# A change to a kernel

A Trainium2 kernel in raw Bass. Each change is traced through the code before it is run; then its result is given, and at the end why.

## The inputs

From the reference program:

~~~python
D_MODEL = 1024
BATCH = 1
SEQ = 256
DEPTH = 2
D_RNN = D_MODEL
N_LRU_BLOCKS = 8
LRU_BLOCK = D_RNN // N_LRU_BLOCKS
CONV_WIDTH = 4
CONV_PAD_LEFT = 1
LRU_C = 8.0
HEAD_DIM = 64
HEADS_PER_GROUP = 4
WINDOWS = (128, 512, 2048)
DILATIONS = (1, 4, 16)
N_GROUPS = len(WINDOWS)
N_ATT_HEADS = N_GROUPS * HEADS_PER_GROUP
ATT_WIDTH = N_ATT_HEADS * HEAD_DIM
ATT_OUT = HEADS_PER_GROUP * HEAD_DIM
ROT_DIM = HEAD_DIM // 4
ROPE_THETA = 500000.0
BAND_BLOCK = 64
N_BRANCHES = 2
IN_WIDTH = 2 * D_RNN + 3 * ATT_WIDTH + N_BRANCHES * D_MODEL
D_FF = 2816
N_EXPERTS = 8
TOP_K = 2
D_EXPERT = 3584
N_DENSE = (DEPTH + 1) // 2
N_MOE = DEPTH // 2
RMS_EPS = 1e-6
kernel_name = "hybrid_rglru_dilated_attn_moe_encoder"
_drawn_inputs = setup_inputs
def setup_inputs(seed: int = 0) -> dict:
    key = jax.random.key(seed)
    ks = jax.random.split(key, 24)
    f32 = jnp.float32
    def nrm(k, shape, fan_in):
        return jax.random.normal(k, shape, f32) * (fan_in ** -0.5)
    u = jax.random.uniform(ks[10], (DEPTH, 2, D_RNN), f32, 0.9, 0.999)
    a0 = u ** (1.0 / LRU_C)
    lru_lambda = jnp.log(a0) - jnp.log1p(-a0)
    return {
        "x": jax.random.normal(ks[0], (BATCH, SEQ, D_MODEL), f32),
        "norm_mix_g": 1.0 + 0.02 * jax.random.normal(ks[1], (DEPTH, D_MODEL), f32),
        "w_in": nrm(ks[2], (DEPTH, D_MODEL, IN_WIDTH), D_MODEL),
        "conv_w": nrm(ks[3], (DEPTH, CONV_WIDTH, D_RNN), CONV_WIDTH),
        "conv_b": 0.02 * jax.random.normal(ks[4], (DEPTH, D_RNN), f32),
        "w_rgate": nrm(ks[5], (DEPTH, 2, N_LRU_BLOCKS, LRU_BLOCK, LRU_BLOCK), LRU_BLOCK),
        "b_rgate": 0.02 * jax.random.normal(ks[6], (DEPTH, 2, D_RNN), f32),
        "w_igate": nrm(ks[7], (DEPTH, 2, N_LRU_BLOCKS, LRU_BLOCK, LRU_BLOCK), LRU_BLOCK),
        "b_igate": 0.02 * jax.random.normal(ks[8], (DEPTH, 2, D_RNN), f32),
        "lru_lambda": lru_lambda,
        "w_proj_lru": nrm(ks[11], (DEPTH, D_RNN, D_MODEL), D_RNN),
        "w_proj_att": nrm(ks[12], (DEPTH, ATT_OUT, D_MODEL), ATT_OUT),
        "w_out": nrm(ks[13], (DEPTH, D_MODEL, D_MODEL), D_MODEL),
        "norm_ffn_g": 1.0 + 0.02 * jax.random.normal(ks[14], (DEPTH, D_MODEL), f32),
        "w_dense_gate": nrm(ks[15], (N_DENSE, D_MODEL, D_FF), D_MODEL),
        "w_dense_up": nrm(ks[16], (N_DENSE, D_MODEL, D_FF), D_MODEL),
        "w_dense_down": nrm(ks[17], (N_DENSE, D_FF, D_MODEL), D_FF),
        "w_router": nrm(ks[18], (N_MOE, D_MODEL, N_EXPERTS), D_MODEL),
        "w_exp_gate": nrm(ks[19], (N_MOE, N_EXPERTS, D_MODEL, D_EXPERT), D_MODEL),
        "w_exp_up": nrm(ks[20], (N_MOE, N_EXPERTS, D_MODEL, D_EXPERT), D_MODEL),
        "w_exp_down": nrm(ks[21], (N_MOE, N_EXPERTS, D_EXPERT, D_MODEL), D_EXPERT),
        "final_norm_g": 1.0 + 0.02 * jax.random.normal(ks[22], (D_MODEL,), f32),
    }
def setup_inputs(seed=0):
    import zlib
    import numpy as np
    out = dict(_drawn_inputs(seed))
    spreads = {}
    factors = {'b_rgate': 3.326, 'b_igate': 2.945, 'final_norm_g': 2.824}
    for name, (base, spread) in spreads.items():
        noise = np.random.default_rng([zlib.crc32(name.encode()), seed]).standard_normal(out[name].shape)
        drawn = base * np.exp(spread * noise) if base else spread * noise
        out[name] = __import__('jax').numpy.asarray(drawn.astype(out[name].dtype))
    for name, factor in factors.items():
        out[name] = (out[name] * factor).astype(out[name].dtype)
    return out
~~~

## The kernel

This version passes the check below. Parts that the changes do not touch are left out, as marked.

~~~python
# ... lines 1 to 3 stand in the diff
from concourse import mybir
F32 = mybir.dt.float32
F32R = mybir.dt.float32r
I32 = mybir.dt.int32
ALU = mybir.AluOpType
ACT = mybir.ActivationFunctionType
AX = mybir.AxisListType
P = 128
D = 1024
KT = D // P
T = 256
TB = T // P
DEPTH = 2
CB = 512
# ... lines 18 to 25 left out
F_DENSE, F_EXP, EXPERTS = 2816, 3584, 8
# ... lines 27 to 29 left out
PART = 2048
HALF = PART // 2
R = 6
# ... lines 33 to 40 left out
DSTEPS = F_DENSE // CB
STRIP = 32
GROUPS_E = 3
CAP = STRIP * GROUPS_E
LANES = P // STRIP
UNITS_E = 2
LANE_W = F_EXP // (UNITS_E * LANES)
UNIT_W = LANES * LANE_W
UNIT_TILES = LANE_W // STRIP
UNIT_PARTS = 2 * KT
def dense_order():
    out = []
    for c in range(DSTEPS + 1):
        kind, parts = ("n", 2) if c < DSTEPS else ("h", 1)
        step = [((w, c), kind, i) for w in ("gate", "up") for i in range(parts)]
        out += sorted(step, key=lambda part: part[2]) if c == 0 else step
        if c:
# ... lines 58 to 75 stand in the diff
        steps.extend([("xg", k, n), ("sq", k, n)])
    norm_half(0, 0)
    steps.append(("tn", 0, 0))
    norm_half(0, 1)
    for L in range(DEPTH):
# ... lines 81 to 147 left out
        if L == 0:
# ... lines 149 to 157 left out
            for j, (name, kind, i) in enumerate(order):
# ... lines 159 to 168 left out
                ended = kind != "n" or name[0] == "down" or i == 1
# ... lines 170 to 179 left out
def tables():
# ... lines 181 to 201 left out
    turn, n = {}, 0
    highs, h = {}, 0
    count = {"tn": 2, "tx": 2, "ty": 2, "tq": 1, "ap": 2, "av": 1, "tm": 2, "th": 2}
    for s in STEPS:
        if s[0] in count:
            turn[s] = n
# ... lines 208 to 210 left out
            highs[s] = h
# ... lines 212 to 218 stand in the diff
    loads = [(STATIC_PARTS + R - 1 - i) // R for i in range(R)] + [0] * (WIDE - R)
    place, value = [], []
    for m in range(EXPERTS * E_PARTS):
        p = (STATIC_PARTS + m) % R if m < R else m if m < WIDE else place[m - WIDE]
# ... lines 223 to 226 left out
PLACE, LANDED_AT, LOADS = wide_ring()
# ... lines 228 to 240 left out
def build(nc, stream, e_in, e_down, gates_w, x_in, norms, consts_in, vecs_in, out, tokens, table):
    with ExitStack() as ctx:
        def keep(name, shape, dt=F32, into=ctx):
            return into.enter_context(nc.sbuf_tensor(name, shape, dt))
        def sem(name):
            return ctx.enter_context(nc.semaphore(name))
        keep("front", [P, 480])
        with ExitStack() as m:
            wide = keep("wide", [P, WIDE, PART], into=m)
        raw = keep("raw", [P, R, PART])
# ... lines 251 to 256 stand in the diff
        gain = keep("gain", [P, D])
        const = keep("const", [P, C_END])
        vec = keep("vec", [P, V_END])
        NC = DEPTH * 2 * KT
# ... lines 261 to 265 left out
        with ExitStack() as m:
            sm = keep("sm", [P, 2, 2, KEYS], into=m)
            pt = [keep(f"pt{i}", [P, KEYS // P, P], into=m) for i in range(2)]
            att_hi = keep("att_hi", [P, 2, T], F32R, m)
# ... lines 270 to 275 stand in the diff
            qk = keep("qk", [P, TB, QK], into=arena)
            v = keep("v", [P, TB, VW], into=arena)
            gy = keep("gy", [P, KT, T], into=arena)
            with ExitStack() as m:
# ... lines 280 to 294 left out
        with ExitStack() as m:
            hid = [keep(f"hid{i}", [P, TB, CB], into=m) for i in range(2)]
            hidT = keep("hidT", [P, 4, T], into=m)
            hT_hi = [keep(f"hT_hi{i}", [P, 4, T], F32R, m) for i in range(2)]
# ... lines 299 to 308 stand in the diff
            y_end = keep("y_end", [P, CB], into=m)
            sel = keep("sel", [P, TB, CAP], into=m)
            selT = keep("selT", [P, T], F32R, m)
# ... lines 312 to 332 left out
            y_rows = keep("y_rows", [P, D], into=m)
# ... lines 334 to 344 stand in the diff
        band = const[:, C_MASK:C_COS].rearrange("p (b k) -> p b k", b=TB)
# ... lines 346 to 369 left out
        landed = [sem(f"part_landed{i}") for i in range(WIDE)]
# ... lines 371 to 373 left out
        used = sem("halves_used")
# ... lines 375 to 419 left out
        e_silu = sem("expert_silu")
        hid_turned = sem("hidden_turned_by_vector")
        hid_low = sem("hidden_remainder")
        e_hid = sem("expert_hidden")
# ... lines 424 to 429 stand in the diff
        rows_landed = sem("expert_rows_landed")
        g_turned = sem("expert_rows_turned")
# ... lines 432 to 437 stand in the diff
        summed = sem("output_added")
        row_act = sem("output_rows_scalar_steps")
        row_dve = sem("output_rows_vector_steps")
        row_blank = sem("output_rows_blank")
        row_stored = sem("output_rows_stored")
# ... lines 443 to 451 left out
        def product_done(eng, key):
            eng.wait_ge(used, LAST_HALF[key])
# ... lines 454 to 457 left out
        def split_hi(act, h):
# ... lines 459 to 461 left out
            elif h % 2 == 0 or h == 1:
                act.wait_ge(landed[part % R], 16 * (part // R + 1))
# ... lines 464 to 489 left out
        def xslice(n):
            return slice(n * CB, (n + 1) * CB)
# ... lines 492 to 502 left out
        U0 = N_HALF
        E_LAST = EXPERTS * E_PARTS
# ... lines 505 to 512 left out
        FETCHES = [0, EXPERTS - 1, 2 * EXPERTS - 1]
# ... lines 514 to 518 left out
        def is_last(pas, e):
            return pas == 0 and type(e) is int and e == EXPERTS - 1
        def outputs_from(pas):
# ... lines 522 to 527 stand in the diff
                eng.wait_ge(landed[PLACE[m]], LANDED_AT[m])
            else:
                p = i % SLOW
                eng.wait_ge(landed[p], 16 * (LOADS[p] + (pas - 1) * E_LAST // SLOW + i // SLOW + 1)
                            + e * (16 * E_PARTS // SLOW))
# ... lines 533 to 538 left out
        def _(sp):
            def load(slot_, part):
                sp.dma_start(raw[:, slot_, :], stream[part, :, :]).then_inc(landed[slot_], 16)
# ... lines 542 to 545 left out
            sp.dma_start(raw[:, 0, 0:HALF], stream[0, :, 0:HALF]).then_inc(first_landed, 16)
            sp.dma_start(raw[:, 0, HALF:PART], stream[0, :, HALF:PART]).then_inc(landed[0], 16)
# ... lines 548 to 550 left out
            with sp.Fori(1, STATIC_PARTS // R) as j:
                for i in range(R):
                    sp.wait_ge(lo_ready, 2 * R * j + 2 * (i + 1) - 2 * R)
# ... lines 554 to 579 left out
            with sp.If(n > CAP):
                for pas in (1, 2):
                    for i in range(SLOW):
                        sp.wait_ge(used, U0 + pas * E_LAST)
                        load_expert(raw, i, i, 0)
                    expert_loads(U0 + pas * E_LAST)
            for b in range(TB):
                for n in range(2):
                    sp.wait_ge(done, 2 * b + n + 1)
                    sp.dma_start(out[b * P:(b + 1) * P, xslice(n)], xn[:, b, xslice(n)]).then_inc(out_sem, 16)
            sp.wait_ge(out_sem, 16 * 2 * TB)
        @block.gpsimd
        def _(pool):
            def load_gain(k):
                pool.dma_start(gain[:, :], norms[k:k + 1, :].to_broadcast([P, D])).then_inc(s_gain, 16)
            pool.wait_ge(landed[R - 1], 16)
# ... lines 596 to 604 left out
                    pool.dma_start(wg[:, :, :, :, :].rearrange("p a b n d -> p (a b n d)"),
                                   gates_w[1, :, :]).then_inc(s_wg, 16)
# ... lines 607 to 614 stand in the diff
            nc.gpsimd.memset(y_rows[:, :], 0.0).then_inc(row_blank, 1)
            pool.wait_ge(row_blank, 1)
            pool.dma_start(table[0:1, :], y_rows[0:1, :]).then_inc(row_stored, 16)
            pool.wait_ge(stored, 16)
            def fetch(n, e):
                pool.wait_ge(index_ready, n + 1 + e)
                nc.gpsimd.indirect_dma_start(fetched[0:CAP, :], None, tokens,
                                             bass.IndirectOffsetOnAxis(ap=index[0:CAP, 0:1], axis=0)).then_inc(rows_landed, 16)
            for e in range(EXPERTS - 1):
# ... lines 624 to 631 stand in the diff
            for k in range(2):
                for b in range(TB):
                    nc.gpsimd.indirect_dma_start(picked[:, 2 * b + k, :], None, table,
                                                 bass.IndirectOffsetOnAxis(ap=pick_i[:, k, b:b + 1], axis=0)
                                                 ).then_inc(pick_landed[2 * b + k], 16)
# ... lines 637 to 642 stand in the diff
                        fetch(FETCHES[pas], e)
        @block.scalar
        def _(act):
# ... lines 646 to 649 left out
            def turn_high(dst, src, idx):
                bank_full(act, idx)
                nc.scalar.activation(dst, src, ACT.Copy).then_inc(turn_hi, 1)
# ... lines 653 to 666 left out
            for s in STEPS:
# ... lines 668 to 694 left out
                elif kind == "evac":
# ... lines 696 to 701 left out
                    if what in ("x", "y", "qkv"):
# ... lines 703 to 707 left out
                        if what != "qkv":
                            dst = xn[:, 0, xslice(n)]
                        else:
                            w = CB if n < 4 else VW - CB
                            dst = qk[:, 0, xslice(n)] if n < 3 else v[:, 0, (n - 3) * CB:(n - 3) * CB + w]
                        nc.scalar.activation(dst, acc(p, 0)[:, 0:w], ACT.Copy,
                                             scale=rstd[:, 0:1]).then_inc(pair_free[p], 1)
                    elif what in ("g0", "g1"):
# ... lines 716 to 721 left out
                        for b in range(TB):
                            dst = qk[:, b, xslice(n)] if what == "g1" else sg0[:, b, xslice(n)]
# ... lines 724 to 828 left out
                elif kind == "tc":
# ... lines 830 to 833 left out
                    nc.scalar.activation(hT_hi[c % 2][:, :, :], hidT[:, :, :], ACT.Copy).then_inc(turn_hi, 1)
# ... lines 835 to 850 left out
            def experts(pas):
                u0 = U0 + pas * E_LAST
                y0 = outputs_from(pas)
                q0 = pas * EXPERTS * UNITS_E
                def gathered():
                    if pas:
# ... lines 857 to 866 stand in the diff
                    nc.scalar.activation(yt[2 * STRIP:CAP, :], turn[0][CAP:P, :], ACT.Copy).then_inc(y_act, 1)
                    act.wait_ge(y_dve, 3 * y0 + 2 + e * 3)
# ... lines 869 to 880 stand in the diff
                        act.wait_ge(route_ready, 1)
                        most_reg.append(act.value_load(most_i[0:1, 0:1], min_val=0, max_val=T))
                    if pas:
                        output(e)
# ... lines 885 to 894 stand in the diff
                act.wait_ge(ms_ready, 2 * DEPTH + b + 1)
                nc.scalar.activation(sd[:, b:b + 1], ms[:, b:b + 1], ACT.Sqrt).then_inc(sd_ready, 1)
            def ends(pas, between=False):
# ... lines 898 to 901 left out
                else:
                    act.wait_ge(used, U0 + (pas + 1) * E_LAST)
                nc.scalar.activation(yt[2 * STRIP:CAP, :], turn[0][CAP:P, :], ACT.Copy).then_inc(y_act, 1)
                act.wait_ge(used, U0 + (pas + 1) * E_LAST)
                nc.scalar.activation(yt[0:2 * STRIP, :], turn[1][2 * STRIP:P, :], ACT.Copy).then_inc(y_act, 3)
# ... lines 907 to 924 left out
        def _(pe):
# ... lines 926 to 929 left out
            def gemm(key, part, hh, s_hi, s_lo, highs=0, banks=(), low=0):
# ... lines 931 to 943 left out
                for k in range(kts):
                    kt = k if kind == "s" else (part * 2 + hh) * kts + k
# ... lines 946 to 985 left out
            for s in STEPS:
# ... lines 987 to 1094 left out
                elif kind == "ap":
                    _, L, w = s
                    for q in range(2):
                        pe.wait_ge(p_scaled, UNITS * L + 2 * w + q + 1)
                        t_ = turn_bank(TURN[s] + q)
# ... lines 1100 to 1103 left out
                elif kind == "av":
# ... lines 1105 to 1109 left out
                    t_ = turn_bank(idx)
# ... lines 1111 to 1116 left out
                elif kind == "tm":
                    _, L, j = s
                    pe.wait_ge(merged, 2 * L + j + 1)
                    for b in range(TB):
                        idx = TURN[s] + b
                        t_ = turn_bank(idx)
                        for k in range(4):
                            kt = 4 * j + k
# ... lines 1125 to 1129 left out
                elif kind == "th":
# ... lines 1131 to 1133 left out
                    for b in range(TB):
                        idx = TURN[s] + b
                        t_ = turn_bank(idx)
# ... lines 1137 to 1148 left out
            both = mask[:, :, :].rearrange("p b e -> p (b e)")
# ... lines 1150 to 1156 left out
            def gather(j):
                for k in range(4):
                    kt = 4 * j + k
# ... lines 1160 to 1169 left out
            def strip(s_):
                return slice(STRIP * s_, STRIP * (s_ + 1))
            def experts(pas):
                c0, y0 = ROUNDS[pas], outputs_from(pas)
                q0 = pas * EXPERTS * UNITS_E
# ... lines 1175 to 1181 left out
                    pe.wait_ge(xs_ready, TB * (j + 1))
                    gather(j)
# ... lines 1184 to 1189 stand in the diff
                                if m == 0:
                                    outputs_ready(e)
                                    pe.wait_ge(selT_ready, pas * EXPERTS + 3 + e)
                                if m >= 2:
# ... lines 1194 to 1205 stand in the diff
                                pe.wait_ge(g_ready, 2 * (pas + 1))
                                if not is_first(pas, e):
# ... lines 1208 to 1213 stand in the diff
                                                           w_[:, r * LANE_W:(r + 1) * LANE_W],
                                                           start=kt == 0, stop=kt == KT - 1)
                        else:
# ... lines 1217 to 1229 stand in the diff
                                for s_, (w_c, t_) in enumerate(((n0, 0), (n0, 1), (n0, 2), (n1, 2))):
                                    ins = nc.tensor.matmul(turn[0][strip(s_), :], h_[:, c * CAP + STRIP * t_:
                                                                                     c * CAP + STRIP * (t_ + 1)], w_c,
                                                           start=first and c == 0, stop=last and c == 1)
# ... lines 1234 to 1238 left out
                            for w_, h_, first, last in put_off:
# ... lines 1240 to 1245 left out
                                if put_off[-1][1] is not h_:
                                    ins.then_inc(used, 1)
                            put_off = []
                        ins.then_inc(used, 1)
                ya, yd = 4 * (y0 + EXPERTS), 3 * (y0 + EXPERTS)
                pe.wait_ge(selT_ready, pas * EXPERTS + EXPERTS + 3)
# ... lines 1252 to 1266 left out
        def _(dve):
# ... lines 1268 to 1659 left out
            def experts(pas):
                y0 = outputs_from(pas)
                q0 = pas * EXPERTS * UNITS_E
                t0 = turns_from(pas)
                def output(e):
# ... lines 1665 to 1668 left out
                    half = yt[0:2 * STRIP, :]
# ... lines 1670 to 1676 left out
                def find_picks():
                    ok, val, hit, sh = (code[:, i, :, :] for i in range(4))
                    first, rest, s_first, s_rest = (pick[:, i, :] for i in range(4))
# ... lines 1680 to 1700 left out
                def add_picked():
                    for k in range(2):
                        for b in range(TB):
# ... lines 1704 to 1706 left out
                            nc.vector.scalar_tensor_tensor(
# ... lines 1708 to 1713 stand in the diff
                        for r in range(P // STRIP):
                            lanes = slice(STRIP * r, STRIP * (r + 1))
                            nc.vector.transpose(
                                rows[STRIP * j:STRIP * (j + 1), :].rearrange("p (b t) -> p b t", b=TB)[:, :, lanes],
                                sel[lanes, :, STRIP * j:STRIP * (j + 1)]).then_inc(rows_turned, 1)
                if pas:
                    dve.wait_ge(index_ready, FETCHES[pas])
                    select(slice(1, 2))
                turn_selection(c0 + 1, 0)
                dve.wait_ge(number_s, TB)
                for e in each_expert(dve, pas):
# ... lines 1725 to 1733 stand in the diff
                            add_output(t0 + m + 1 + e * E_TURNS, m // 2, m % 2, turn[m % 2][:, :],
                                       column(e))
                    dve.wait_ge(rows_turned, TURNED_G * (c0 + 1) + e * TURNED_G)
                    dve.wait_ge(selT_ready, 3)
                    nc.vector.tensor_copy(selT[0:CAP, :], rows[0:CAP, :]).then_inc(selT_ready, 1)
                    if not is_last(pas, e):
                        dve.wait_ge(g_full, 2 * (pas + 1))
                        select(column(e + 2))
                        dve.wait_ge(selT_ready, pas * EXPERTS + 4 + e)
# ... lines 1743 to 1746 left out
                        dve.wait_ge(index_s, 2 * FETCHES[pas] + 1 + e * 2)
                        nc.vector.tensor_reduce(row_sum[0:CAP, :], weighed[0:CAP, :], AX.X,
                                                ALU.add).then_inc(index_s, 1)
                        dve.wait_ge(index_s, 2 * FETCHES[pas] + 2 + e * 2)
# ... lines 1751 to 1754 left out
                    for u in range(UNITS_E):
                        if is_last(pas, e) and u == UNITS_E - 1:
                            add_picked()
# ... lines 1758 to 1781 stand in the diff
                dve.wait_ge(picked_added, 2 * TB)
                if pas == 0:
                    dve.wait_ge(rows_done, 1)
                else:
                    dve.wait_ge(used, U0 + (pas + 1) * E_LAST)
                nc.vector.tensor_copy(y_end[0:CAP, :], turn[0][0:CAP, :]).then_inc(y_dve, 1)
                dve.wait_ge(used, U0 + (pas + 1) * E_LAST)
                dve.wait_ge(y_act, 4 * (y0 + EXPERTS) + 4)
                half = yt[0:2 * STRIP, :]
                nc.vector.tensor_tensor(half, turn[1][0:2 * STRIP, :], half, ALU.add).then_inc(y_dve, 2)
# ... lines 1792 to 1795 left out
            def last_norm():
                dve.wait_ge(s_gain, 16 * 2 * DEPTH)
                def mean(b):
                    one = slice(b, b + 1)
                    dve.wait_ge(final_sum, TB + 1 + b)
                    link(nc.vector.tensor_tensor(ms[:, one], ss[:, 0, one], ss[:, 1, one], ALU.add))
                    nc.vector.tensor_scalar(ms[:, one], ms[:, one], 1.0 / D, EPS, ALU.mult, ALU.add).then_inc(ms_ready, 1)
                def inverse(b):
                    one = slice(b, b + 1)
                    dve.wait_ge(sd_ready, 2 * DEPTH + b + 1)
                    nc.vector.reciprocal(rstd[:, one], sd[:, one]).then_inc(rstd_ready, 1)
# ... lines 1807 to 1837 left out
def part_of(w, kind, i):
    if kind == "s":
        return pack_cols(w, 2, D).reshape(P, 2, 2, CB).transpose(0, 2, 1, 3).reshape(P, PART)
    kt = {"n": 4, "h": 8, "w": 2}[kind]
    return pack_cols(w[i * kt * P:(i + 1) * kt * P], kt, w.shape[1]).reshape(P, PART)
def weight_stream(inp):
# ... lines 1844 to 1850 left out
    for L in range(DEPTH):
# ... lines 1852 to 1871 left out
        if L == 0:
            for name, kind, part in dense_order():
# ... lines 1874 to 1878 left out
                else:
                    w = inp["w_dense_" + name[0]][0][:, f:f + CB]
                put(w, kind, part)
    assert n == STATIC_PARTS
# ... lines 1883 to 1889 stand in the diff
            np.ascontiguousarray(down).reshape(EXPERTS * N_DOWN, P, PART))
def token_order():
    return np.arange(T).reshape(T // RES, RES).transpose().reshape(T)
# ... lines 1893 to 1944 left out
~~~

## The check

Each version is built for the chip and then run in the instruction-level simulator with its race detector on. The run must end, and the outputs must be finite and agree with the reference within bounds. A version can fail by a data race, a semaphore race, a deadlock, NaN or inf, wrong values, a read of memory that it has not written, or a refusal by the build. The simulator fills memory that was never written with NaN and refuses most reads of bytes that still belong to an earlier tile. The race detector takes semaphore waits and drains, with what follows from them, as order. Queue order serves between TensorE's matmuls and transposes, except in the row-tile case below; on another engine it does not order a compute instruction's write after an earlier compute instruction's read, whatever the distance. It also counts as data races, when nothing orders them, two engines on one PSUM bank and 32-partition quadrant, reads included; two matmuls from different row tiles of one tiling mode into one bank and quadrant; and two Pool instructions in which different Q7 cores both read or both write the same 16 partitions, the cores being counted from each operand's start partition. A wait on an engine's compute instruction covers its earlier compute instructions. Most reads of SBUF or PSUM bytes last written under another tensor's name are refused, padding included.

## Change 1, to the kernel above

~~~diff
--- before.py
+++ after.py
@@ -1,3 +1,4 @@
+from collections import deque
 from contextlib import ExitStack
 import numpy as np
 import concourse.bass as bass
@@ -58,18 +59,23 @@
             out += [(("down", c - 1, n), "n", 0) for n in range(2)]
     return out[:-1] + [(("down", DSTEPS, 0), "s", 0)] + out[-1:]
 def expert_order():
-    out = [("in", u, kt, m) for u in range(UNITS_E) for kt in range(KT) for m in range(2)]
+    out = [("in", u, kt + k, m) for u in range(UNITS_E) for kt in range(0, KT, 2) for m in range(2) for k in range(2)]
     return out + [("down", d) for d in range(UNITS_E * UNIT_TILES // 2)]
 E_ORDER = expert_order()
 E_PARTS = len(E_ORDER)
 N_IN = E_ORDER.index(("down", 0))
 N_DOWN = E_PARTS - N_IN
 AT_COMBINE = [2, 2, 4, 4]
+WHOLE = N_DOWN // 4 * 4
 HID_TURNS = TB * (P // STRIP) ** 2
 PUT_OFF = 3
 E_TURNS = 4
 TURNED_G = GROUPS_E * (P // STRIP)
 SLOW = 2
+SETS = 4
+ROW_ACT = 12
+ROW_DVE = 5
+BY_GROUP = (2, 0, 1)
 def schedule():
     steps = []
     def norm_half(k, n):
@@ -212,7 +218,6 @@
     return half_at, last_half, pair, freed, kinds, turn, n, 2 * len(todo), highs
 HALF_AT, LAST_HALF, PAIR, FREED, KIND, TURN, N_TURN, N_HALF, HIGHS = tables()
 STATIC_PARTS = N_HALF // 2
-TOTAL_PARTS = STATIC_PARTS + EXPERTS * E_PARTS
 assert E_PARTS % SLOW == 0 and LANE_W % STRIP == 0 and UNIT_W <= PART
 WIDE = R + H
 def wide_ring():
@@ -251,6 +256,8 @@
         w_hi = keep("w_hi", [P, H, HALF], F32R)
         w_lo = keep("w_lo", [P, H, HALF], F32R)
         x = keep("x", [P, TB, D])
+        with ExitStack() as m:
+            sums_a = keep("sums_a", [P, SETS // 2, 4, CB], into=m)
         a_hi = keep("a_hi", [P, KT, T], F32R)
         a_lo = keep("a_lo", [P, KT, T], F32R)
         xn = keep("xn", [P, TB, D])
@@ -270,6 +277,8 @@
             att_lo = keep("att_lo", [P, 2, T], F32R, m)
         with ExitStack() as m:
             picked = keep("picked", [P, 2 * TB, D], into=m)
+        with ExitStack() as m:
+            sums_w = keep("sums_w", [P, SETS // 2, 4, CB], into=m)
         keep("wg_place", [P, 4 * KT * P])
         arena = ExitStack()
         with arena:
@@ -299,10 +308,12 @@
             hT_lo = [keep(f"hT_lo{i}", [P, 4, T], F32R, m) for i in range(2)]
         with ExitStack() as m:
             xs = keep("xs", [P, TB, D], into=m)
-            gT = keep("gT", [P, KT, CAP], into=m)
+            gTs = [keep(f"gT{i}", [P, KT, CAP], into=m) for i in range(2)]
             fetched = keep("fetched", [P, D], into=m)
             eh = [keep(f"eh{i}", [P, LANE_W], into=m) for i in range(GROUPS_E)]
             hT = keep("hT", [P, UNITS_E * UNIT_TILES, CAP], into=m)
+            with ExitStack() as m2:
+                spare = keep("spare", [P, 4, CB], into=m2)
             y_hi = keep("y_hi", [P, D], F32R, m)
             y_lo = keep("y_lo", [P, D], F32R, m)
             yt = keep("yt", [P, CB], into=m)
@@ -334,11 +345,14 @@
         bank = [ctx.enter_context(nc.psum_tensor(f"bank{i}", [P, CB], F32)) for i in range(4)]
         mid = ctx.enter_context(nc.psum_tensor("mid", [P, 2, CB], F32))
         turn = [ctx.enter_context(nc.psum_tensor(f"turn{i}", [P, CB], F32)) for i in range(2)]
+        sT = xn[:, :, :].rearrange("p b d -> p (b d)")[:, 0:4 * N_DOWN * STRIP].rearrange(
+            "p (s d t) -> p s d t", s=4, d=N_DOWN)
         early = [bank[0][:, :], bank[1][:, :], bank[2][:, :]]
         late = [bank[3][:, :], mid[:, 0, :], mid[:, 1, :]]
         def acc(p, b):
             return mid[:, b, :] if p == 2 else bank[2 * p + b][:, :]
         ident = const[:, C_ID:C_ID + P]
+        high_0, high_1, low_0, low_1 = (spare[:, n, :] for n in range(4))
         iota = const[:, C_IOTA:C_IOTA + P]
         before = const[:, C_BEFORE:C_BEFORE + P]
         ones = const[:, C_ONES:C_ONES + P]
@@ -424,6 +438,11 @@
         hT_turned = sem("hidden_turned")
         number_s = sem("token_numbers")
         rows_turned = sem("selection_turned")
+        h_sums = sem("hidden_sums")
+        w_first = sem("weight_sums_first_pair")
+        w_second = sem("weight_sums_third")
+        w_sums = sem("weight_sums_ready")
+        w_sums_used = sem("weight_sums_used")
         index_s = sem("row_number_steps")
         index_ready = sem("row_numbers_ready")
         stored = sem("tokens_stored")
@@ -432,6 +451,7 @@
         selT_ready = sem("selection_rows_ready")
         g_full = sem("gather_full")
         g_ready = sem("gathered")
+        y_blank = sem("output_parts_blank")
         rows_done = sem("first_bank_of_last_output")
         y_act = sem("output_scalar_steps")
         y_dve = sem("output_vector_steps")
@@ -522,6 +542,19 @@
             return (-EXPERTS, 1, EXPERTS + 2)[pas]
         def turns_from(pas):
             return E_TURNS * outputs_from(pas)
+        def seven(pas, e):
+            return pas == 0 and not is_last(pas, e)
+        def gT_of(pas, e):
+            return gTs[e % 2] if pas == 0 else gTs[0]
+        def weights_of(pas, i, e):
+            if pas:
+                return raw[:, i % SLOW, :]
+            if e or i >= R:
+                return wide[:, PLACE[e * E_PARTS + i], :]
+            return raw[:, PLACE[i], :]
+        def set_of(n):
+            n = n % SETS
+            return (sums_a, sums_w)[n // (SETS // 2)][:, n % (SETS // 2), :, :]
         def part_landed(eng, pas, i, e):
             if pas == 0:
                 m = e * E_PARTS + i
@@ -607,8 +640,9 @@
             pool.wait_ge(ms_ready, 2 * DEPTH)
             nc.gpsimd.memset(slot[:, :, :], -1.0).then_inc(blank, 1)
             nc.gpsimd.memset(share[:, :, :], 0.0).then_inc(blank, 1)
-            for blank_ in (selT, y_hi, y_lo):
-                nc.gpsimd.memset(blank_[:, :].bitcast(F32), 0.0).then_inc(selT_ready, 1)
+            nc.gpsimd.memset(selT[:, :].bitcast(F32), 0.0).then_inc(selT_ready, 1)
+            for n in range(2):
+                nc.gpsimd.memset(spare[:, 2 * n:2 * n + 2, :], 0.0).then_inc(selT_ready, 1)
             pool.wait_ge(s_gain, 16 * 2 * DEPTH)
             pool.wait_ge(xs_ready, 2 * TB)
             pool.dma_start(tokens.rearrange("(b p) d -> p b d", p=P), xs[:, :, :]).then_inc(stored, 16)
@@ -624,8 +658,7 @@
                 if e:
                     pool.wait_ge(g_turned, TURNED_G * e)
                 fetch(FETCHES[0], e)
-                pool.wait_ge(row_act, 3 * (e + 1))
-                pool.wait_ge(row_dve, e + 1)
+                pool.wait_ge(row_dve, ROW_DVE * (e + 1))
                 pool.dma_start(table[1 + e * CAP:1 + (e + 1) * CAP, :], y_rows[0:CAP, :]).then_inc(row_stored, 16)
             pool.wait_ge(row_stored, 16 * EXPERTS)
             pool.wait_ge(pick_ready, 2 * TB)
@@ -637,6 +670,9 @@
             pool.wait_ge(route_ready, 1)
             n = pool.value_load(most_i[0:1, 0:1], min_val=0, max_val=T)
             with pool.If(n > CAP):
+                pool.wait_ge(used, U0 + E_LAST)
+                for blank_ in (y_hi, y_lo):
+                    nc.gpsimd.memset(blank_[:, :].bitcast(F32), 0.0).then_inc(y_blank, 1)
                 for pas in (1, 2):
                     for e in range(EXPERTS):
                         pool.wait_ge(g_turned, TURNED_G * (FETCHES[pas] + e))
@@ -857,10 +893,11 @@
                         act.wait_ge(g_turned, TURNED_G * FETCHES[pas])
                     for j in range(2):
                         act.wait_ge(g_full, 2 * pas + j + 1)
-                        nc.scalar.activation(gT[:, 4 * j:4 * j + 4, :],
+                        nc.scalar.activation(gTs[0][:, 4 * j:4 * j + 4, :],
                                              early[j][:, 0:4 * CAP].rearrange("p (k t) -> p k t", k=4),
                                              ACT.Copy).then_inc(g_ready, 1)
                 def output(e):
+                    act.wait_ge(y_blank, 2)
                     act.wait_ge(used, u0 + e * E_PARTS)
                     nc.scalar.activation(y_hi[0:CAP, xslice(0)], turn[0][0:CAP, :], ACT.Copy).then_inc(y_act, 1)
                     nc.scalar.activation(yt[0:2 * STRIP, :], turn[1][2 * STRIP:P, :], ACT.Copy).then_inc(y_act, 1)
@@ -869,12 +906,23 @@
                     act.wait_ge(y_act, 4 * y0 + 3 + e * 4)
                     nc.scalar.activation(y_hi[0:CAP, xslice(1)], yt[0:CAP, :], ACT.Copy).then_inc(y_act, 1)
                 def output_rows(e):
+                    def piece(dst, src):
+                        nc.scalar.activation(dst, src, ACT.Copy).then_inc(row_act, 1)
                     act.wait_ge(used, u0 + e * E_PARTS)
-                    act.wait_ge(row_stored, 16 * e)
-                    nc.scalar.activation(y_rows[0:CAP, xslice(0)], turn[0][0:CAP, :], ACT.Copy).then_inc(row_act, 1)
-                    nc.scalar.activation(yt[0:2 * STRIP, :], turn[1][2 * STRIP:P, :], ACT.Copy).then_inc(row_act, 1)
-                    nc.scalar.activation(y_rows[2 * STRIP:CAP, xslice(1)], turn[0][CAP:P, :],
-                                         ACT.Copy).then_inc(row_act, 1)
+                    act.wait_ge(selT_ready, 3)
+                    piece(yt[64:96, :], late[2][0:32, :])
+                    piece(high_0[0:32, :], late[2][64:96, :])
+                    piece(high_0[64:96, :], late[2][96:128, :])
+                    piece(high_1[64:96, :], late[2][32:64, :])
+                    piece(high_1[0:32, :], turn[0][96:128, :])
+                    piece(yt[0:64, :], turn[1][0:64, :])
+                    piece(low_1[64:96, :], turn[1][96:128, :])
+                    piece(high_0[32:64, :], turn[1][32:64, :])
+                    piece(low_0[0:32, :], turn[1][64:96, :])
+                    piece(low_0[32:64, :], turn[1][64:96, :])
+                    act.wait_ge(row_dve, ROW_DVE * (e - 1) + 1)
+                    piece(low_1[32:64, :], high_1[0:32, :])
+                    piece(high_1[32:64, :], high_1[0:32, :])
                 gathered()
                 for e in each_expert(act, pas):
                     if is_last(pas, e):
@@ -885,10 +933,10 @@
                     elif e:
                         output_rows(e)
                     for u in range(UNITS_E):
-                        act.wait_ge(used, u0 + (u + 1) * UNIT_PARTS - 1 + e * E_PARTS)
-                        for t_ in range(GROUPS_E):
+                        act.wait_ge(used, u0 + (u + 1) * UNIT_PARTS - 2 + e * E_PARTS)
+                        for n_, t_ in enumerate(BY_GROUP):
                             if not is_first(pas, e) or u:
-                                act.wait_ge(hT_turned, GROUPS_E * (q0 + u - 1) + t_ + 1 + e * (GROUPS_E * UNITS_E))
+                                act.wait_ge(hT_turned, GROUPS_E * (q0 + u - 1) + n_ + 1 + e * (GROUPS_E * UNITS_E))
                             nc.scalar.activation(eh[t_][:, :], early[t_][:, 0:LANE_W],
                                                  ACT.Silu).then_inc(e_silu, 1)
             def last_deviation(b):
@@ -1184,6 +1232,8 @@
                 pe.wait_ge(route_ready, 1)
                 for e in each_expert(pe, pas):
                     put_off = []
+                    owed_0, owed_1 = deque(), deque()
+                    gT = gT_of(pas, e)
                     for i, (what, *which) in enumerate(E_ORDER):
                         for m, at_ in enumerate(AT_COMBINE):
                             if i == at_ and pas:
@@ -1194,12 +1244,7 @@
                                     pe.wait_ge(summed, 4 * y0 + m - 1 + e * 4)
                                 combine(m)
                         part_landed(pe, pas, i, e)
-                        if pas:
-                            w_ = raw[:, i % SLOW, :]
-                        elif e or i >= R:
-                            w_ = wide[:, PLACE[e * E_PARTS + i], :]
-                        else:
-                            w_ = raw[:, PLACE[i], :]
+                        w_ = weights_of(pas, i, e)
                         if what == "in":
                             u, kt, m = which
                             if i == 0:
@@ -1208,6 +1253,8 @@
                                     pe.wait_ge(g_turned, TURNED_G * FETCHES[pas] + e * TURNED_G)
                             if kt == 0 and not (is_first(pas, e) and u == 0):
                                 pe.wait_ge((e_silu, e_hid)[m], GROUPS_E * (q0 + u) + e * (GROUPS_E * UNITS_E))
+                            if kt == 0 and u == 0 and m == 1 and pas == 0 and e:
+                                pe.wait_ge(row_act, ROW_ACT * (e - 1) + 4)
                             for t_ in range(GROUPS_E):
                                 for r in range(LANES):
                                     ins = nc.tensor.matmul((early, late)[m][t_][strip(r), 0:LANE_W], gT[:, kt, strip(t_)],
@@ -1217,13 +1264,49 @@
                             if i == N_IN and pas:
                                 pe.wait_ge(summed, 4 * y0 + 4 + e * 4)
                             elif i == N_IN and e:
-                                pe.wait_ge(row_act, 3 * e)
-                                pe.wait_ge(row_dve, e)
+                                pe.wait_ge(row_act, ROW_ACT * e)
+                                pe.wait_ge(row_dve, ROW_DVE * e)
                             d = which[0]
                             for u in range(UNITS_E):
                                 if d == u * UNIT_TILES // 2:
                                     pe.wait_ge(hT_turned, GROUPS_E * (q0 + u + 1) + e * (GROUPS_E * UNITS_E))
                             first, last = i == N_IN, i == E_PARTS - 1
+                            if seven(pas, e):
+                                for u in range(UNITS_E):
+                                    if d == u * UNIT_TILES // 2:
+                                        pe.wait_ge(h_sums, 4 * (q0 + u + 1) + e * (4 * UNITS_E))
+                                pe.wait_ge(w_sums, e * N_DOWN + d + 1)
+                                t1, t3, t2, t4 = (set_of(e * N_DOWN + d)[:, j, :] for j in range(4))
+                                s1, s2, s3, s4 = (sT[:, j, d, :] for j in range(4))
+                                b11, b12, b21, b22 = (w_[:, j * CB:(j + 1) * CB] for j in range(4))
+                                a11, a12, a21, a22, a31, a32 = (hT[:, 2 * d + c, strip(t_)] for t_ in range(GROUPS_E)
+                                                                for c in range(2))
+                                owed_0.extend([(a31, b11), (a32, b21)])
+                                owed_1.extend([(a31, b12), (a32, b22)])
+                                def term(bank_, lane, h_, b_, from_=0, to=N_DOWN - 1):
+                                    return nc.tensor.matmul(bank_[strip(lane), :], h_, b_, start=d == from_, stop=d == to)
+                                term(turn[0], 0, a11, b11)
+                                term(turn[1], 1, s3, t3)
+                                term(turn[1], 2, s1, t1)
+                                term(turn[0], 3, s2, t2)
+                                term(turn[1], 0, a12, b21)
+                                term(turn[0], 1, a22, t4).then_inc(w_sums_used, 1)
+                                if first:
+                                    pe.wait_ge(e_hid, GROUPS_E * (q0 + UNITS_E - 1) + 1 + e * (GROUPS_E * UNITS_E))
+                                term(late[2], 2, s4, b22)
+                                ins = term(late[2], 3, *owed_1.popleft())
+                                if d % 4 or d >= WHOLE:
+                                    term(late[2], 0, *owed_0.popleft(), 1)
+                                    term(late[2], 1, *owed_1.popleft(), 1)
+                                    ins = term(turn[0], 2, *owed_0.popleft(), 1)
+                                    if d % 4 == 1 and d < WHOLE:
+                                        ins = nc.tensor.matmul(late[2][strip(3), :], *owed_1.popleft(), start=False, stop=False)
+                                    elif d < WHOLE:
+                                        ins = term(turn[1], 3, *owed_0.popleft(), 2, WHOLE - 1)
+                                ended = (0, 1, 1, 2)[d % 4] if d < WHOLE else 1
+                                if ended:
+                                    ins.then_inc(used, ended)
+                                continue
                             h_ = hT[:, 2 * d:2 * d + 2, :].rearrange("p c t -> p (c t)")
                             for c in range(2):
                                 n0, n1 = (w_[:, c * D + n * CB:c * D + (n + 1) * CB] for n in range(2))
@@ -1708,6 +1791,52 @@
                                 out=x[:, b, :], in0=picked[:, 2 * b + k, :], scalar=pick[:, 2 + k, b:b + 1],
                                 in1=x[:, b, :], op0=ALU.mult, op1=ALU.add).then_inc(picked_added, 1)
                 c0 = ROUNDS[pas]
+                def turn_fetched(e):
+                    dve.wait_ge(rows_landed, 16 * (FETCHES[pas] + 1) + e * 16)
+                    gT = gT_of(pas, e + 1)
+                    for t_ in range(GROUPS_E):
+                        own_ = fetched[STRIP * t_:STRIP * (t_ + 1), :].rearrange("p (k f) -> p k f", f=P)
+                        for z in range(P // STRIP):
+                            lanes = slice(STRIP * z, STRIP * (z + 1))
+                            nc.vector.transpose(gT[lanes, :, STRIP * t_:STRIP * (t_ + 1)],
+                                                own_[:, :, lanes]).then_inc(g_turned, 1)
+                def hidden_sums(e, u):
+                    n = 4 * (q0 + u + e * UNITS_E)
+                    own_ = hT[:, u * UNIT_TILES:(u + 1) * UNIT_TILES, :].rearrange("p (d c) t -> p d c t", c=2)
+                    a11, a12 = (own_[:, :, c, 0:STRIP] for c in range(2))
+                    a21, a22 = (own_[:, :, c, STRIP:2 * STRIP] for c in range(2))
+                    half = UNIT_TILES // 2
+                    s1, s2, s3, s4 = (sT[:, j, u * half:(u + 1) * half, :] for j in range(4))
+                    nc.vector.tensor_tensor(s1, a21, a22, ALU.add).then_inc(h_sums, 1)
+                    nc.vector.tensor_tensor(s3, a11, a21, ALU.subtract).then_inc(h_sums, 1)
+                    dve.wait_ge(h_sums, n + 1)
+                    nc.vector.tensor_tensor(s2, s1, a11, ALU.subtract).then_inc(h_sums, 1)
+                    dve.wait_ge(h_sums, n + 3)
+                    nc.vector.tensor_tensor(s4, a12, s2, ALU.subtract).then_inc(h_sums, 1)
+                def weight_sums(e, parts):
+                    def last_sum_of(d):
+                        n = e * N_DOWN + d
+                        own_ = set_of(n)
+                        w_ = weights_of(pas, N_IN + d, e)
+                        dve.wait_ge(w_second, n + 1)
+                        nc.vector.tensor_tensor(own_[:, 3, :], w_[:, 2 * CB:3 * CB], own_[:, 2, :],
+                                                ALU.subtract).then_inc(w_sums, 1)
+                    for d in parts:
+                        n = e * N_DOWN + d
+                        own_ = set_of(n)
+                        w_ = weights_of(pas, N_IN + d, e)
+                        blocks = w_.rearrange("p (c n f) -> p c n f", c=2, n=2)
+                        part_landed(dve, pas, N_IN + d, e)
+                        if n >= SETS:
+                            dve.wait_ge(w_sums_used, n - SETS + 1)
+                        nc.vector.tensor_tensor(own_[:, 0:2, :], blocks[:, :, 1, :], blocks[:, 0, :, :],
+                                                ALU.subtract).then_inc(w_first, 1)
+                        if d > parts[0]:
+                            last_sum_of(d - 1)
+                        dve.wait_ge(w_first, n + 1)
+                        nc.vector.tensor_tensor(own_[:, 2, :], own_[:, 1, :], w_[:, 0:CB],
+                                                ALU.add).then_inc(w_second, 1)
+                    last_sum_of(parts[-1])
                 def turn_selection(n, e):
                     dve.wait_ge(sel_ready, TB * n + e * TB)
                     for j in range(GROUPS_E):
@@ -1725,9 +1854,26 @@
                     if is_last(pas, e):
                         most_reg.append(dve.value_load(most_i[0:1, 0:1], min_val=0, max_val=T))
                     if pas == 0 and e:
-                        dve.wait_ge(row_act, 3 * e - 1)
-                        nc.vector.tensor_tensor(y_rows[0:2 * STRIP, xslice(1)], turn[1][0:2 * STRIP, :],
-                                                yt[0:2 * STRIP, :], ALU.add).then_inc(row_dve, 1)
+                        before_a, before_d = ROW_ACT * (e - 1), ROW_DVE * (e - 1)
+                        one = slice(0, STRIP)
+                        dve.wait_ge(row_act, before_a + 5)
+                        nc.vector.tensor_tensor(high_1[one, :], turn[0][one, :], high_1[one, :],
+                                                ALU.add).then_inc(row_dve, 1)
+                        dve.wait_ge(row_act, before_a + 6)
+                        nc.vector.tensor_tensor(yt[0:CAP, :], turn[0][0:CAP, :], yt[0:CAP, :],
+                                                ALU.add).then_inc(row_dve, 1)
+                        dve.wait_ge(row_act, before_a + 10)
+                        nc.vector.tensor_tensor(high_0[0:CAP, :], high_0[0:CAP, :], low_0[0:CAP, :],
+                                                ALU.add).then_inc(row_dve, 1)
+                        dve.wait_ge(row_stored, 16 * e)
+                        dve.wait_ge(row_act, before_a + 11)
+                        dve.wait_ge(row_dve, before_d + 2)
+                        nc.vector.tensor_tensor(y_rows[0:CAP, xslice(0)], yt[0:CAP, :], low_1[0:CAP, :],
+                                                ALU.add).then_inc(row_dve, 1)
+                        dve.wait_ge(row_act, before_a + 12)
+                        dve.wait_ge(row_dve, before_d + 3)
+                        nc.vector.tensor_tensor(y_rows[0:CAP, xslice(1)], high_0[0:CAP, :], high_1[0:CAP, :],
+                                                ALU.add).then_inc(row_dve, 1)
                     elif pas:
                         output(e)
                         for m in range(4):
@@ -1758,24 +1904,26 @@
                         done_ = GROUPS_E * (q0 + u)
                         step_e = GROUPS_E * UNITS_E
                         dve.wait_ge(used, U0 + pas * E_LAST + (u + 1) * UNIT_PARTS + e * E_PARTS)
-                        for t_ in range(GROUPS_E):
-                            dve.wait_ge(e_silu, done_ + t_ + 1 + e * step_e)
+                        for n_, t_ in enumerate(BY_GROUP):
+                            dve.wait_ge(e_silu, done_ + n_ + 1 + e * step_e)
                             nc.vector.tensor_tensor(eh[t_][:, :], late[t_][:, 0:LANE_W], eh[t_][:, :],
                                                     ALU.mult).then_inc(e_hid, 1)
-                        for t_ in range(GROUPS_E):
-                            dve.wait_ge(e_hid, done_ + t_ + 1 + e * step_e)
+                        for n_, t_ in enumerate(BY_GROUP):
+                            dve.wait_ge(e_hid, done_ + n_ + 1 + e * step_e)
                             nc.vector.transpose(
                                 hT[:, u * UNIT_TILES:(u + 1) * UNIT_TILES, STRIP * t_:STRIP * (t_ + 1)],
                                 eh[t_][:, :].rearrange("p (k f) -> p k f", f=STRIP)).then_inc(hT_turned, 1)
-                    if not is_last(pas, e):
-                        dve.wait_ge(rows_landed, 16 * (FETCHES[pas] + 1) + e * 16)
+                        if seven(pas, e):
+                            dve.wait_ge(hT_turned, done_ + GROUPS_E + e * step_e)
+                            hidden_sums(e, u)
+                            if u == 0:
+                                turn_fetched(e)
+                                weight_sums(e, range(SETS))
+                            else:
+                                weight_sums(e, range(SETS, N_DOWN))
+                    if pas and not is_last(pas, e):
                         dve.wait_ge(used, U0 + pas * E_LAST + N_IN + e * E_PARTS)
-                        for t_ in range(GROUPS_E):
-                            own_ = fetched[STRIP * t_:STRIP * (t_ + 1), :].rearrange("p (k f) -> p k f", f=P)
-                            for z in range(P // STRIP):
-                                lanes = slice(STRIP * z, STRIP * (z + 1))
-                                nc.vector.transpose(gT[lanes, :, STRIP * t_:STRIP * (t_ + 1)],
-                                                    own_[:, :, lanes]).then_inc(g_turned, 1)
+                        turn_fetched(e)
             def ends(pas):
                 y0, te = outputs_from(pas), turns_from(pas) + EXPERTS * E_TURNS
                 last = slice(EXPERTS, EXPERTS + 1)
@@ -1883,7 +2031,7 @@
     return out
 def expert_weights(inp):
     both = np.stack([inp["w_exp_gate"][0], inp["w_exp_up"][0]], axis=1)
-    both = both.reshape(EXPERTS, 2, KT, P, UNITS_E, UNIT_W).transpose(0, 4, 2, 1, 3, 5)
+    both = both.reshape(EXPERTS, 2, KT // 2, 2, P, UNITS_E, UNIT_W).transpose(0, 5, 2, 1, 3, 4, 6)
     down = inp["w_exp_down"][0].reshape(EXPERTS, UNITS_E, LANES, UNIT_TILES, STRIP, D).transpose(0, 1, 3, 2, 4, 5)
     down = down.reshape(EXPERTS, N_DOWN, 2, P, D).transpose(0, 1, 3, 2, 4)
     return (np.ascontiguousarray(both).reshape(EXPERTS * N_IN, P, UNIT_W),
~~~

### Trace

1. Hunks in diff order.
- `deque` import; no effect on the device.
- `expert_order`: each unit's "in" parts now come in kt pairs, gate, gate, up, up; new constants `SETS = 4`, `ROW_ACT = 12`, `ROW_DVE = 5`, `BY_GROUP`, `WHOLE`.
- `TOTAL_PARTS` removed.
- New aliases `sums_a` (over `a_hi`, `a_lo`), `sums_w` (over `wg_place`), `spare` (over `y_hi`, `y_lo`); `gT` becomes two `gTs`.
- `sT` is a view of `xn`; `high_0`..`low_1` are views of `spare`.
- Semaphores `h_sums`, `w_first`, `w_second`, `w_sums`, `w_sums_used`, `y_blank`; helpers `seven`, `gT_of`, `weights_of`, `set_of`.
- Pool: `spare` memsets, `row_act` wait dropped, `y_hi`/`y_lo` memsets moved into the `If`.
- ScalarE: twelve-piece `output_rows` reading `late[2]`, `turn[0]`, `turn[1]`; the Silu wait becomes `- 2`.
- TensorE: `row_act` waits; seven-product down path into `turn[0]`, `turn[1]`, `late[2]`.
- VectorE: `turn_fetched`, `hidden_sums`, `weight_sums`, five output adds.
- Host: `expert_weights` reordered.

2. Shapes. `LANE_W` = 448, `UNIT_TILES` = 14, `N_IN` = 32, `N_DOWN` = 14, `E_PARTS` = 46, `WHOLE` = 12. `sT` needs 4·14·32 = 1792 of the 2048 columns of `xn`. `sums_a` is 2·4·512 floats = 16 KiB, the size of `a_hi` plus `a_lo`. `spare` is 8 KiB, the size of `y_hi` plus `y_lo`. The second `gTs` adds 3 KiB; the total cannot be formed from the printed lines.

3. Part order. Parts of a unit end gate kt6, gate kt7, up kt6, up kt7, so the gate is complete at part 14 of 16, which is `UNIT_PARTS - 2`. The host transpose yields (expert, unit, kt pair, m, k), the order of `E_ORDER`. Both agree.

4. `used` per expert. For d = 0..11 `ended` gives (0, 1, 1, 2) three times, 12; d = 12, 13 give 1 each; 14 in all, as before. Does a slot get released while `owed` products still need it? d=0 leaves `owed_0` with 2 and `owed_1` with 1. At d=1 `owed_0` has 4 and pops its two d=0 entries, `owed_1` has 3 and pops 3; one release, for part 0. At d=2 `owed_0` has 4 and pops 3, both d=1 entries among them; part 1 is released. At d=3 it has 3 and pops 3; two releases. d = 12, 13 empty both queues each trip. No early release.

5. PSUM flags. Every lane is its own 32-partition quadrant with one group; `start` falls on the lane's first matmul (d=0, d=1 with `from_=1`, d=2 for `turn[1]` lane 3). The Trainium skill, "PSUM — Partial Sum Buffer", states that `first_mm` clears bits per bank and written quadrant, so the lanes are independent.

6. Arithmetic. `own_[:, 0:2]` = (b12 − b11, b22 − b12) = t1, t3; t2 = t3 + b11; t4 = b21 − t2. Rows 0:32, first half: a11·b11 + a12·b21. Rows 32:64, first half: a22·t4 + s3·t3 + (s2·t2 + a11·b11), the Winograd C21 with t4's sign folded in. C12 = s4·b22 + s1·t1 + U2 and C22 = s3·t3 + s1·t1 + U2 are assembled from `high_0`, `low_0`, `high_1`. `low_1[0:32]` and `low_0[64:96]` stay at the memset zero under the name `spare`. Rows 64:96 add three partial lanes for the first half and two for the second. The sums are complete.

7. Can `weight_sums` deadlock against TensorE? At u=0, d = 0..3 needs parts 32..35 of expert e while TensorE may stand in unit 1, whose first up part (18) waits for `e_hid`, already given. The wide ring depth is in lines left out; TensorE can finish all 32 "in" parts without more VectorE work, since Silu of u=0 needs only `hT_turned` given earlier, so the loads arrive. At u=1, n waits `w_sums_used >= n - 3`. TensorE at d needs `w_sums >= d + 1`; `last_sum_of(d - 1)` follows the wait of trip d, which needs TensorE to have passed d − 4 only. No cycle.

8. PSUM sharing in `output_rows`. ScalarE pieces 1–4 read `late[2]`; TensorE's first write there for e waits `row_act >= 12(e-1) + 4`. Piece 5 reads `turn[0]` quadrant 3; VectorE reads `turn[0]` after count 5. Pieces 6–10 read `turn[1]`, which VectorE no longer reads here. TensorE's down phase waits for 12e and 5e. Its first down write into `late[2]` waits `e_hid` for count 1 of the last unit, which is `t_ = 2` under `BY_GROUP`; the `hT_turned` wait at d=0 covers only u=0, so this added line is the one that closes it.

9. Write after read on ScalarE's pieces. For expert e+1 the pieces overwrite `yt`, `high_0`, `low_1`, read by VectorE's adds of e. ScalarE waits `used >= u0 + (e+1)·46`, and TensorE's down phase of e waited `row_dve >= 5e`; ordered. Within one round piece 12 writes `high_1[32:64]` after `row_dve` +1. VectorE's third add reads `high_0`, `low_0` after count 10. The `y_rows` write waits `row_stored >= 16e`; pool's store waits `row_dve >= 5(e+1)`. For e=1 that is 16, the blank row's store; closed.

10. `gTs` double buffer. `turn_fetched(e)` writes `gTs[(e+1) % 2]`, last read by the "in" parts of e−1; VectorE has waited `used` past unit 0 of e. In the old form expert 7 read the single `gT`; `gT_of(0, 7)` = `gTs[1]`, written at e=6. Later passes use `gTs[0]` with the old wait. The `fetched` overwrite still waits `g_turned`.

11. `sT` and `hT`. `hidden_sums(e, 0)` overwrites s1..s4 read by the down phase of e−1, which ended before `used` reached unit 0 of e. In `hidden_sums`, s2 reads s1 after `n + 1`, s4 reads s2 after `n + 3`. All operands start at partition 0. Whether `xn` has a late reader or writer in the expert phase lies in lines left out; `xs_ready` precedes the gather.

12. Aliases. `sums_a`, `sums_w` are written by VectorE before TensorE reads them under those names. `sums_w` is 16 KiB against `wg_place` of 4096 floats = 16 KiB. The last expert's `ends(0)` path: the `y_hi`/`y_lo` memsets with `selT_ready` are gone, and `spare` now owns those bytes. Printed `ends` lines use `yt` and `y_end`; the lines that might touch `y_hi` are left out. Inside the `If`, the pool memsets wait `used >= U0 + E_LAST`, which follows TensorE's wait on `row_dve >= 35`. `selT_ready` still gains 3 from pool. The two `spare` memsets write disjoint columns from partition 0, the same cores per partition.

13. Weighing. No printed line gives a certain fault. The riskiest new access is TensorE's write into `late[2]`, closed by `pe.wait_ge(row_act, ROW_ACT * (e - 1) + 4)` and the `e_hid` wait under `if first`. Remaining exposure: SBUF space for the extra 3 KiB, a removed `TOTAL_PARTS` still used, and reads of `y_hi` in the unprinted `ends`. The version is forecast to pass.

Verdict before the run: it passes the check (chance of passing: 66 in 100).

### Result

The version passed the check. It also gave the right result on a Trainium2 chip.

## Why change 1 passed

A near version read memory that it had not written, or went out of bounds:

~~~text
RuntimeError: Attempt to read data for sbuf tensor spare (id: 61) accessed memory that's potentially conflicting with
  - y_lo (line 249, 
~~~

From that version to this one:

~~~diff
--- before.py
+++ after.py
@@ -452,4 +452,5 @@
         g_full = sem("gather_full")
         g_ready = sem("gathered")
+        y_blank = sem("output_parts_blank")
         rows_done = sem("first_bank_of_last_output")
         y_act = sem("output_scalar_steps")
@@ -640,6 +641,7 @@
             nc.gpsimd.memset(slot[:, :, :], -1.0).then_inc(blank, 1)
             nc.gpsimd.memset(share[:, :, :], 0.0).then_inc(blank, 1)
-            for blank_ in (selT, y_hi, y_lo):
-                nc.gpsimd.memset(blank_[:, :].bitcast(F32), 0.0).then_inc(selT_ready, 1)
+            nc.gpsimd.memset(selT[:, :].bitcast(F32), 0.0).then_inc(selT_ready, 1)
+            for n in range(2):
+                nc.gpsimd.memset(spare[:, 2 * n:2 * n + 2, :], 0.0).then_inc(selT_ready, 1)
             pool.wait_ge(s_gain, 16 * 2 * DEPTH)
             pool.wait_ge(xs_ready, 2 * TB)
@@ -669,4 +671,7 @@
             n = pool.value_load(most_i[0:1, 0:1], min_val=0, max_val=T)
             with pool.If(n > CAP):
+                pool.wait_ge(used, U0 + E_LAST)
+                for blank_ in (y_hi, y_lo):
+                    nc.gpsimd.memset(blank_[:, :].bitcast(F32), 0.0).then_inc(y_blank, 1)
                 for pas in (1, 2):
                     for e in range(EXPERTS):
@@ -893,4 +898,5 @@
                                              ACT.Copy).then_inc(g_ready, 1)
                 def output(e):
+                    act.wait_ge(y_blank, 2)
                     act.wait_ge(used, u0 + e * E_PARTS)
                     nc.scalar.activation(y_hi[0:CAP, xslice(0)], turn[0][0:CAP, :], ACT.Copy).then_inc(y_act, 1)
~~~

`spare` is allocated in a scope that closes at once, so `y_hi` and `y_lo` take the same 8 KiB: `high_0`, `high_1` lie over `y_hi`, `low_0`, `low_1` over `y_lo`. Four of the five output adds read whole `0:CAP` ranges, but of `low_0` and `low_1` ScalarE's pieces fill only `low_0[0:32]`, `low_0[32:64]`, `low_1[32:64]` and `low_1[64:96]`. The strips `low_0[64:96]` and `low_1[0:32]` must be zero and are written by the blanking alone.

The deciding rule is the check's: most reads of bytes last written under another tensor's name are refused, these adds' reads included. The near version zeroed those bytes as `y_lo`, and the message names that pair, `spare` against `y_lo`. It does not name the instruction; likely it is the add of `high_0[0:CAP, :]` and `low_0[0:CAP, :]`, the first to reach such a strip. This version blanks them with `nc.gpsimd.memset(spare[:, 2 * n:2 * n + 2, :], 0.0)`, still three increments of `selT_ready`, and `output_rows` waits `selT_ready >= 3` before its pieces. The `y_hi`, `y_lo` memsets move into the `If`, after `pool.wait_ge(used, U0 + E_LAST)`, and `output(e)` waits `y_blank >= 2`. The near version's bytes were zeros as well; no run of it on a chip is shown.

The trace in hindsight. Steps 6 and 12 decided it: the unwritten strips stay zero "under the name `spare`". Steps 2 (space total), 7 (ring depth), 11 (late users of `xn`) and 12 (`y_hi` in `ends`) rested on left-out lines. Step 13 ranked TensorE's write into `late[2]` riskiest, while the near version broke at the alias of step 12. The result settles the space for the second `gTs`, the removed `TOTAL_PARTS`, and `y_hi` in `ends(0)`; whether the `If(n > CAP)` path ran is not shown.

To carry over. When a change lays a new tensor over old ones and reads it over more partitions than the copies fill, list the strips left to the blanking and check that the memset writes them under the new name, with a wait before the first read.
